# Expert block loop: weight-load schedule on the sync queue, and output-slot handshake between scatter and its writers

A Trainium2 kernel in raw Bass, reviewed for correctness before it was run.

## The reference

~~~python
import math
import jax, jax.numpy as jnp
from jax import lax
import numpy as np
D_MODEL = 1024
BATCH = 1
SEQ = 512
DEPTH = 1
D_RWKV = D_MODEL
RWKV_HEAD = 64
RWKV_HEADS = D_RWKV // RWKV_HEAD
LORA_W = 64
LORA_A = 64
LORA_G = 128
DECAY_SCALE = math.exp(-0.5)
GN_EPS = 64e-5
D_CONV = D_MODEL
CONV_WIDTH = 31
N_EXPERTS = 64
TOP_K = 8
N_GROUPS = 8
TOPK_GROUPS = 4
D_EXPERT = 256
D_SHARED = 256
ROUTED_SCALE = 2.5
MOE_BLOCK = 1024
N_BRANCH = 2
LN_EPS = 1e-5
RW_SPLITS = (D_RWKV, D_RWKV, D_RWKV, LORA_W, LORA_W, LORA_A, LORA_A, LORA_G)
RW_COLS = sum(RW_SPLITS)
P_TOTAL = RW_COLS + 2 * D_CONV + N_BRANCH * D_MODEL
kernel_name = "hybrid_rwkv7_conformer_moe_encoder"
def layer_norm(x, w=None, b=None, eps=LN_EPS):
    xf = x.astype(jnp.float32)
    mu = jnp.mean(xf, -1, keepdims=True)
    var = jnp.mean(jnp.square(xf - mu), -1, keepdims=True)
    y = (xf - mu) * lax.rsqrt(var + eps)
    if w is not None:
        y = y * w.astype(jnp.float32) + b.astype(jnp.float32)
    return y.astype(x.dtype)
def centred_shift(p, mu_prev, mu_next):
    p_prev = jnp.pad(p, ((0, 0), (1, 0), (0, 0)))[:, :-1]
    p_next = jnp.pad(p, ((0, 0), (0, 1), (0, 0)))[:, 1:]
    return p + mu_prev * (p_prev - p) + mu_next * (p_next - p)
def wkv7_scan(r, w, k, v, kk, a, reverse):
    B, S, H, N = r.shape
    xs = tuple(jnp.swapaxes(t, 0, 1) for t in (r, w, k, v, kk, a))
    def step(state, inp):
        r_t, w_t, k_t, v_t, kk_t, a_t = inp
        s_kk = jnp.einsum('bhvk,bhk->bhv', state, kk_t)
        new = (state * w_t[:, :, None, :]
               - s_kk[..., None] * (kk_t * a_t)[:, :, None, :]
               + v_t[..., None] * k_t[:, :, None, :])
        read = state if reverse else new
        return new, jnp.einsum('bhvk,bhk->bhv', read, r_t)
    _, ys = lax.scan(step, jnp.zeros((B, H, N, N), jnp.float32), xs, reverse=reverse)
    return jnp.swapaxes(ys, 0, 1)
def rwkv7_branch(p_rw, w0, w_up, a0, a_up, g_up, k_k, k_a, r_k, lnx_w, lnx_b):
    B, S, _ = p_rw.shape
    H, N = RWKV_HEADS, RWKV_HEAD
    f32 = jnp.float32
    idx = np.cumsum(RW_SPLITS)[:-1].tolist()
    r, k, v, wl_f, wl_b, al_f, al_b, gl = jnp.split(p_rw.astype(f32), idx, axis=-1)
    heads = lambda t: t.reshape(B, S, H, N)
    g = jax.nn.sigmoid(gl) @ g_up.astype(f32)
    kk = heads(k * k_k.astype(f32))
    kk = kk / jnp.maximum(jnp.linalg.norm(kk, axis=-1, keepdims=True), 1e-12)
    r_h, v_h = heads(r), heads(v)
    outs = []
    ks = []
    for d, (wl, al) in enumerate(((wl_f, al_f), (wl_b, al_b))):
        decay = jnp.exp(-DECAY_SCALE * jax.nn.sigmoid(w0[d].astype(f32) + jnp.tanh(wl) @ w_up[d].astype(f32)))
        a = jax.nn.sigmoid(a0[d].astype(f32) + al @ a_up[d].astype(f32))
        k_d = k * (1.0 + (a - 1.0) * k_a.astype(f32))
        ks.append(k_d)
        outs.append(wkv7_scan(r_h, heads(decay), heads(k_d), v_h, kk, heads(a), reverse=(d == 1)))
    y = outs[0] + outs[1]
    mu = jnp.mean(y, -1, keepdims=True)
    var = jnp.mean(jnp.square(y - mu), -1, keepdims=True)
    y = ((y - mu) * lax.rsqrt(var + GN_EPS)).reshape(B, S, D_RWKV) * lnx_w.astype(f32) + lnx_b.astype(f32)
    bonus = jnp.sum(r_h * heads(ks[0]) * r_k.astype(f32), -1, keepdims=True) * v_h
    return (y + bonus.reshape(B, S, D_RWKV)) * g
def conformer_conv_branch(p_conv, conv_w, conv_b, cnorm_w, cnorm_b, cpw_w, cpw_b):
    h_a, h_b = jnp.split(p_conv, 2, axis=-1)
    h = h_a * jax.nn.sigmoid(h_b)
    pad = CONV_WIDTH // 2
    h = lax.conv_general_dilated(h, conv_w[:, None, :].astype(h.dtype), window_strides=(1,),
                                 padding=[(pad, pad)], dimension_numbers=('NWC', 'WIO', 'NWC'),
                                 feature_group_count=D_CONV) + conv_b
    h = jax.nn.silu(layer_norm(h, cnorm_w, cnorm_b))
    return h @ cpw_w + cpw_b
def token_mix(u, w_in, shift_mu, w0, w_up, a0, a_up, g_up, k_k, k_a, r_k, lnx_w, lnx_b,
              conv_w, conv_b, cnorm_w, cnorm_b, cpw_w, cpw_b, gate_b, w_o):
    proj = u @ w_in
    p_rw, p_conv, p_gate = jnp.split(proj, [RW_COLS, RW_COLS + 2 * D_CONV], axis=-1)
    p_rw = centred_shift(p_rw, shift_mu[0], shift_mu[1])
    y_a = rwkv7_branch(p_rw, w0, w_up, a0, a_up, g_up, k_k, k_a, r_k, lnx_w, lnx_b).astype(u.dtype)
    y_b = conformer_conv_branch(p_conv, conv_w, conv_b, cnorm_w, cnorm_b, cpw_w, cpw_b)
    g_a, g_b = jnp.split(jax.nn.sigmoid(p_gate + gate_b.reshape(-1)), N_BRANCH, axis=-1)
    return (g_a * y_a + g_b * y_b) @ w_o
def moe_ffn(u, router_w, router_b, exp_gate, exp_up, exp_down, sh_gate, sh_up, sh_down):
    B, S, D = u.shape
    T = B * S
    f32 = jnp.float32
    ut = u.reshape(T, D)
    scores = jax.nn.sigmoid(ut.astype(f32) @ router_w.astype(f32))
    sel = scores + router_b.astype(f32)
    grp = sel.reshape(T, N_GROUPS, N_EXPERTS // N_GROUPS)
    grp_score = jnp.sum(lax.top_k(grp, 2)[0], -1)
    _, gidx = lax.top_k(grp_score, TOPK_GROUPS)
    rows = jnp.arange(T)[:, None]
    gmask = jnp.zeros((T, N_GROUPS), bool).at[rows, gidx].set(True)
    emask = jnp.repeat(gmask, N_EXPERTS // N_GROUPS, axis=1)
    _, eidx = lax.top_k(jnp.where(emask, sel, -jnp.inf), TOP_K)
    w_sel = jnp.take_along_axis(scores, eidx, axis=1)
    w_sel = w_sel / jnp.sum(w_sel, -1, keepdims=True) * ROUTED_SCALE
    gate = jnp.zeros((T, N_EXPERTS), f32).at[rows, eidx].set(w_sel)
    blk = math.gcd(T, MOE_BLOCK)
    def expert_block(args):
        ub, gb = args
        h = jax.nn.silu(jnp.einsum('td,edf->tef', ub, exp_gate)) * jnp.einsum('td,edf->tef', ub, exp_up)
        h = h * gb[..., None].astype(h.dtype)
        return jnp.einsum('tef,efd->td', h, exp_down)
    routed = lax.map(expert_block, (ut.reshape(T // blk, blk, D), gate.reshape(T // blk, blk, N_EXPERTS)))
    shared = (jax.nn.silu(ut @ sh_gate) * (ut @ sh_up)) @ sh_down
    return (routed.reshape(T, D).astype(u.dtype) + shared).reshape(B, S, D)
def setup_inputs(seed: int = 0) -> dict:
    key = jax.random.key(seed)
    ks = iter(jax.random.split(key, 48))
    L, D, E, F, Fs = DEPTH, D_MODEL, N_EXPERTS, D_EXPERT, D_SHARED
    beta = (8.0 * DEPTH) ** -0.25
    nrm = lambda shape, s: jax.random.normal(next(ks), shape, jnp.float32) * s
    uni = lambda shape, lo, hi: jax.random.uniform(next(ks), shape, jnp.float32, lo, hi)
    gain = lambda shape: 1.0 + nrm(shape, 0.05)
    return {
        "x": nrm((BATCH, SEQ, D), 1.0),
        "c": nrm((BATCH, D), 1.0),
        "ada_w": nrm((L, D, 6 * D), 0.5 * D ** -0.5),
        "ada_b": nrm((L, 6 * D), 0.02),
        "w_in": nrm((L, D, P_TOTAL), D ** -0.5),
        "shift_mu": uni((L, 2, RW_COLS), 0.0, 0.5),
        "w0": uni((L, 2, D_RWKV), -5.0, 1.0),
        "w_up": nrm((L, 2, LORA_W, D_RWKV), 0.1),
        "a0": nrm((L, 2, D_RWKV), 0.2),
        "a_up": nrm((L, 2, LORA_A, D_RWKV), 0.5 * LORA_A ** -0.5),
        "g_up": nrm((L, LORA_G, D_RWKV), LORA_G ** -0.5),
        "k_k": 0.85 + nrm((L, D_RWKV), 0.05),
        "k_a": gain((L, D_RWKV)),
        "r_k": nrm((L, RWKV_HEADS, RWKV_HEAD), 0.1),
        "lnx_w": gain((L, D_RWKV)),
        "lnx_b": nrm((L, D_RWKV), 0.02),
        "conv_w": nrm((L, CONV_WIDTH, D_CONV), CONV_WIDTH ** -0.5),
        "conv_b": nrm((L, D_CONV), 0.02),
        "cnorm_w": gain((L, D_CONV)),
        "cnorm_b": nrm((L, D_CONV), 0.02),
        "cpw_w": nrm((L, D_CONV, D), beta * D_CONV ** -0.5),
        "cpw_b": nrm((L, D), 0.02),
        "gate_b": nrm((L, N_BRANCH, D), 0.1),
        "w_o": nrm((L, D, D), beta * D ** -0.5),
        "ln1_w": gain((L, D)),
        "ln1_b": nrm((L, D), 0.02),
        "router_w": nrm((L, D, E), D ** -0.5),
        "router_b": nrm((L, E), 0.01),
        "exp_gate": nrm((L, E, D, F), D ** -0.5),
        "exp_up": nrm((L, E, D, F), D ** -0.5),
        "exp_down": nrm((L, E, F, D), beta * F ** -0.5),
        "sh_gate": nrm((L, D, Fs), D ** -0.5),
        "sh_up": nrm((L, D, Fs), D ** -0.5),
        "sh_down": nrm((L, Fs, D), beta * Fs ** -0.5),
        "ln2_w": gain((L, D)),
        "ln2_b": nrm((L, D), 0.02),
    }
def reference(x, c, ada_w, ada_b, w_in, shift_mu, w0, w_up, a0, a_up, g_up, k_k, k_a, r_k,
              lnx_w, lnx_b, conv_w, conv_b, cnorm_w, cnorm_b, cpw_w, cpw_b, gate_b, w_o,
              ln1_w, ln1_b, router_w, router_b, exp_gate, exp_up, exp_down,
              sh_gate, sh_up, sh_down, ln2_w, ln2_b):
    alpha = (2.0 * DEPTH) ** 0.25
    for l in range(DEPTH):
        mod = jax.nn.silu(c) @ ada_w[l] + ada_b[l]
        sh1, sc1, gt1, sh2, sc2, gt2 = jnp.split(mod[:, None, :], 6, axis=-1)
        u1 = layer_norm(x) * (1.0 + sc1) + sh1
        mix = token_mix(u1, w_in[l], shift_mu[l], w0[l], w_up[l], a0[l], a_up[l], g_up[l],
                        k_k[l], k_a[l], r_k[l], lnx_w[l], lnx_b[l], conv_w[l], conv_b[l],
                        cnorm_w[l], cnorm_b[l], cpw_w[l], cpw_b[l], gate_b[l], w_o[l])
        x = layer_norm(alpha * x + (1.0 + gt1) * mix, ln1_w[l], ln1_b[l])
        u2 = layer_norm(x) * (1.0 + sc2) + sh2
        ffn = moe_ffn(u2, router_w[l], router_b[l], exp_gate[l], exp_up[l], exp_down[l],
                      sh_gate[l], sh_up[l], sh_down[l])
        x = layer_norm(alpha * x + (1.0 + gt2) * ffn, ln2_w[l], ln2_b[l])
    return x
_drawn_inputs = setup_inputs
def setup_inputs(seed=0):
    import zlib
    import numpy as np
    out = dict(_drawn_inputs(seed))
    spreads = {}
    factors = {'lnx_b': 2.804, 'conv_b': 2.867, 'cnorm_b': 3.016, 'ln2_b': 2.943, 'cnorm_w': 2.823}
    for name, (base, spread) in spreads.items():
        noise = np.random.default_rng([zlib.crc32(name.encode()), seed]).standard_normal(out[name].shape)
        drawn = base * np.exp(spread * noise) if base else spread * noise
        out[name] = __import__('jax').numpy.asarray(drawn.astype(out[name].dtype))
    for name, factor in factors.items():
        out[name] = (out[name] * factor).astype(out[name].dtype)
    return out
~~~

## The kernel before

This version passed the check below.

Parts that the change does not touch are left out, as marked.

~~~python
from contextlib import ExitStack
import math
import concourse.bass as bass
from concourse import mybir
F32 = mybir.dt.float32
I32 = mybir.dt.int32
F32R = mybir.dt.float32r
ALU = mybir.AluOpType
ACT = mybir.ActivationFunctionType
AX_X = mybir.AxisListType.X
P = 128
T = 512
D = 1024
KC = D // P
TT = T // P
CW = 31
PAD = CW // 2
LN_EPS = 1e-5
RW_COLS = 3 * D + 4 * 64 + 128
MODS = 6
RW_TILES = RW_COLS // P
NPAR = 8
def hold(pool, sem, value, held):
    pool.wait_ge(sem, value)
    pool.sem_inc(held, 1)
class Chain:
    def __init__(self, eng, sem, held=None):
        self.eng, self.sem, self.n, self.trip, self.held = eng, sem, 0, 0, held
    def enter(self, trip, length):
# ... lines 30 to 44 left out
class Scope:
# ... lines 46 to 51 left out
    def sb(self, name, shape, dt=F32):
        return self.ctx.enter_context(self.nc.sbuf_tensor(f"{self.stage}_{name}", list(shape), dt))
    def ps(self, name, shape=(P, 512)):
        return self.ctx.enter_context(self.nc.psum_tensor(f"{self.stage}_{name}", list(shape), F32))
    def sem(self, name):
        self.sems.append(self.nc.alloc_semaphore(f"{self.stage}_{name}"))
        return self.sems[-1]
HD = 64
C = 64
LEVELS = 6
MASKS = {"mlow": (LEVELS - 1, C // 2), "mup": (LEVELS - 1, C // 2), "mg": (2, 2, C), "side": (2,), "eye": (C,),
         "sum64": (P,), "mean64": (P,), "cmask": (T,)}
def scan_masks(nc, g, ch, mlow, mup, mg):
    sum64, mean64, cmask = (g[n] for n in ("sum64", "mean64", "cmask"))
    def keep(ap, base, pattern, mult, op=ALU.is_ge):
        ch(nc.gpsimd.affine_select(out=ap, in_=ap, compare_op=op, fill=0.0, base=base, pattern=pattern,
                                   channel_multiplier=mult))
    def same_block(ap, b, lo_half=0, half=None):
        size = 2 * b if half is None else b
        keep(ap, -lo_half, [[-2 * b, P // (2 * b)], [0, 2 * b]], 1)
# ... lines 72 to 107 left out
N_COLS, N_PAR = 6, 7
def modulation_and_norm(nc, g, x, c, ada_w, ada_b, shift_mu, conv_w, conv_b, cnorm_w, cnorm_b, cpw_b, gate_b,
                        w0, a0, k_k, k_a, r_k, lnx_w, lnx_b, w_in):
    with ExitStack() as ctx:
        s = Scope(nc, ctx, "mod")
        GROUP = 512
        NG = 2 * D // GROUP
# ... lines 115 to 143 left out
        ROW_LOADS = 15
        BIAS_ROW = N_COLS * KC + 2 * RW_TILES
# ... lines 146 to 305 left out
RKV = ("r", "k", "v")
TILES = [(kind, i) for i in range(KC) for kind in ("hb", "ha")] \
# ... lines 308 to 310 left out
N_U = len(TILES)
TILES += [("cpw", n) for n in range(KC)]
RAW, SPLIT, BANKS_P, N_ST = 5, 4, 5, 4
MOD_AFTER = list(range(20, 44, 3))
# ... lines 315 to 334 left out
def projections_and_conv(nc, g, ada_w, ada_b, w_in, cpw_w, w_up, a_up):
    with ExitStack() as ctx:
        s = Scope(nc, ctx, "proj")
        N = len(TILES)
        quota, ends = tap_plan()
        E_CONV = ends[-1]
# ... lines 341 to 344 left out
        QRI, KB = [g["QRI0"], g["QRI1"]], [g["KB0"], g["KB1"]]
# ... lines 346 to 350 left out
        MG = 4 * D // KC
        MC = MG // P
# ... lines 353 to 371 left out
        S = {n: s.sem(n) for n in names}
# ... lines 373 to 643 left out
        def _(v):
# ... lines 645 to 651 left out
            def evict(n):
# ... lines 653 to 665 left out
                elif kind == "cpw":
                    v.wait_ge(S["tile_done"], n + 1)
                    nc.vector.scalar_tensor_tensor(wait_stored(v, n), src[:], cols[:, 3, i:i + 1], gb[:, i],
                                                   ALU.add, ALU.mult).then_inc(out, 1)
            def taps(count):
                for _ in range(count):
                    q, at = divmod(progress[0], 2 * CW)
# ... lines 673 to 760 left out
NCH = T // C
PAIRS = D // P
JOBS = 2 * PAIRS
DS = math.exp(-0.5)
GN_EPS = 64e-5
HALF_C = C // 2
QUAD = NCH // 2
STEPS = LEVELS - 1
N_BANKS = 4
HEADS = [slice(h * HD, (h + 1) * HD) for h in range(2)]
MID = 4 * C
BANKS_OF = {**{f"O{j}": 2 for j in range(1, STEPS + 1)}, "GB": 2, "GK": 2, "ZW": 2, "AC": 2, "PR": 2, "MV": 2, "TQ": 1, "TV": 1, "TK": 1,
            "TB": 1, "SS": 1, "VAR": 1, "MEAN": 1, "BO": 1, "G": 1}
OF_PAIR = ("TV", "SS", "VAR", "MEAN", "BO", "G")
BANK_ORDER = (("O1", 0), ("PR", -1), ("VAR", -4), ("TQ", 0), ("O2", 0), ("TV", 0), ("O3", 0), ("SS", 2), ("MV", 0), ("O4", 0),
# ... lines 776 to 804 left out
def rwkv(nc, g, w_up, a_up, g_up):
    plan = BankPlan()
    with ExitStack() as ctx:
# ... lines 808 to 821 left out
        GC = g["GC"]
        QRI, KB = [g["QRI0"], g["QRI1"]], [g["KB0"], g["KB1"]]
# ... lines 824 to 832 left out
        W, AC, RP = (s.sb(n, [P, NCH, 2, C]) for n in ("W", "AC", "RP"))
# ... lines 834 to 846 left out
        S = {n: s.sem(n) for n in names}
# ... lines 848 to 859 left out
        def pair(p, first=0):
            return first <= p < PAIRS
        def after(eng, sem, count):
            if count > 0:
                eng.wait_ge(sem, count)
        def banks(key):
            b, n, _ = plan.place[key]
# ... lines 867 to 924 left out
        def _(pool):
# ... lines 926 to 1031 left out
            for p in range(-2, PAIRS + 1):
                J = 2 * p
# ... lines 1034 to 1052 left out
        def _(pe):
# ... lines 1054 to 1139 left out
            def load_start(J):
# ... lines 1141 to 1143 left out
                pe.wait_ge(S["sx_ready"], J + 1)
                after(pe, S["tt_ready"], STEPS * J)
                for c in range(2):
                    for q, src in enumerate((T0s[J % 2], Tts[J % 2])):
# ... lines 1148 to 1194 left out
            def value_sums(J, at):
# ... lines 1196 to 1198 left out
                if at == 0:
                    wait_read(pe, "TK", J)
                    wait_read(pe, "TV", J - d)
                    wait_read(pe, "GK", J)
                    after(pe, S["y_full"], J)
                    if d == 0:
                        after(pe, S["y_read"], J // 2)
                else:
                    pe.wait_ge(S["ys_done"], 4 * J + 1)
                of_y, of_s = at, 1 - at
                for i in range(QUAD):
                    for h in range(2):
                        n, c = QUAD * h + i, 2 * i + of_y
                        cs, ks = slice(c * C, (c + 1) * C), HEADS[of_y]
                        ins = add(ybank[HEADS[h], cs], Vtm[ks, n], MKs[d][ks, n, 1], d == 0 and at == 0 and i == 0)
                    for h in range(2):
                        n, c = QUAD * h + i, 2 * i + of_s
                        if c == order(d)[NCH - 1]:
                            continue
                        cs, ks = slice(c * C, (c + 1) * C), HEADS[of_s]
                        ins = add(sbank[HEADS[h], cs], Kt[ks, n], Vtm[ks, n],
                                  at == 0 and i == (0 if order(d)[NCH - 1] != of_s else 1))
                ins.then_inc(S["ys_done"], 1)
            def applied_sums(J, at):
# ... lines 1223 to 1230 left out
                for i in range(QUAD):
                    for h in range(2):
                        n, m, c = QUAD * h + i, slot(h, i), 2 * i + of_y
                        cs, ks = slice(c * C, (c + 1) * C), HEADS[of_y]
                        ins = add(ybank[HEADS[h], cs], AC[ks, m, 1], RBs[d][ks, n, 0], False)
                    for h in range(2):
                        n, m, c = QUAD * h + i, slot(h, i), 2 * i + of_s
                        if c == order(d)[NCH - 1]:
                            continue
                        cs, ks = slice(c * C, (c + 1) * C), HEADS[of_s]
                        ins = add(sbank[HEADS[h], cs], RBs[d][ks, n, 1], AC[ks, m, 1], False)
                ins.then_inc(S["ys_done" if at == 0 else "s_full"], 1)
            def state(J, n):
                if not job(J):
                    return
                c = order(J % 2)[n]
                cs = slice(c * C, (c + 1) * C)
                if n == 1:
                    wait_read(pe, "PR", J)
                    pe.sem_inc(S["ys_done"], 1)
                pe.wait_ge(S["s_ready"], 7 * J + n)
                if n < NCH - 1:
# ... lines 1253 to 1259 left out
            for p in range(-2, PAIRS + 2):
                J = 2 * p
# ... lines 1262 to 1330 left out
        def _(act):
# ... lines 1332 to 1340 left out
            def tanh_parts(q):
# ... lines 1342 to 1349 left out
                wait_read(act, "ZW", q)
                act.sem_inc(S["th"], 1)
            def exps(q):
                if not job(q, 2):
# ... lines 1354 to 1402 left out
            def deviation_root(p):
                if pair(p):
                    after(act, S["scaled"], p)
                    now_read(nc.scalar.activation(rstd[:], wait_full(act, "VAR", 2 * p), ACT.Sqrt, bias=g["eps"][:, 1:2]), "VAR", 2 * p)
            def copy_applied(J):
# ... lines 1408 to 1436 left out
            def copy_k(J):
                if job(J):
                    o = wait_full(act, "TK", J)
                    after(act, S["ys_done"], 4 * J - 2)
                    now_read(nc.scalar.activation(Kt[:].rearrange("p (h i) t -> p h i t", h=2), by_head(o), ACT.Copy), "TK", J)
            def copy_v(J):
                if job(J):
                    o = wait_full(act, "TV", J)
                    after(act, S["ys_done"], 4 * J - 2)
                    if J >= 1:
                        wait_full(act, "MV", J - 1)
                    now_read(nc.scalar.activation(Vtm[:].rearrange("p (h i) t -> p h i t", h=2), by_head(o), ACT.Copy), "TV", J)
            def copy_bonus(p):
                if pair(p):
                    after(act, S["merged"], p - 2)
                    now_read(nc.scalar.activation(bon[p % 3][:], wait_full(act, "BO", 2 * p), ACT.Copy), "BO", 2 * p)
            def copy_gate(p):
                if pair(p):
                    after(act, S["merged"], p - 2)
                    now_read(nc.scalar.activation(gbuf[p % 3][:], wait_full(act, "G", 2 * p), ACT.Copy), "G", 2 * p)
            for done in ("th", "exps"):
                act.sem_inc(S[done], 2)
            for done in ("kk_done", "kk_sq"):
                act.sem_inc(S[done], 1)
            for p in range(-2, PAIRS + 2):
                J = 2 * p
# ... lines 1463 to 1510 left out
        def _(v):
            ch = Chain(v, S["vchain"])
            v.sem_inc(S["kk_rn"], 4)
            v.sem_inc(S["scanned"], 2)
            def norm_floor(p):
                if pair(p, 1):
                    wait_read(v, "SS", 2 * p)
                    ch.mark(nc.vector.tensor_scalar(nrm[:], nrm[:], 1e-12, None, ALU.max))
            def norm_inverse(p, quarter):
                if pair(p, 1):
                    ch.wait()
                    cs = slice(quarter * P, (quarter + 1) * P)
                    nc.vector.reciprocal(nrm[:, cs], nrm[:, cs]).then_inc(S["kk_rn"], 1)
            def inverse_deviation(p, quarter):
                if pair(p):
                    wait_read(v, "VAR", 2 * p)
                    cs = slice(quarter * P, (quarter + 1) * P)
                    ch.mark(nc.vector.reciprocal(rstd[:, cs], rstd[:, cs]))
            def scan(q):
                if job(q, 2):
                    v.wait_ge(S["logw"], q + 1)
                    v.wait_ge(S["exps"], q)
                    r = slice(None) if q % 2 == 0 else slice(None, None, -1)
                    nc.vector.tensor_tensor_scan(Ls[:, r], cmask[:], lw[:, r], 0.0, ALU.mult, ALU.add).then_inc(S["scanned"], 1)
            def read_by(ins, of, q):
                if of == "keys":
                    now_read(ins, "GB", q)
            def start_of(q):
                if job(q):
                    o = wait_full(v, "GB", q)[:, :, 0:MID].rearrange("p h (b t) -> p h b t", b=2)
                    to = T0s[q % 2][:].rearrange("p (b h i) t -> p h b (i t)", b=2, h=2)
                    after(v, S["t_full"], STEPS * (q - 2) + 1)
                    ins = nc.vector.tensor_tensor(to, o, rep(rep(mz[q % 2][:].rearrange("p a b t -> p (a b t)"), 2), 2), ALU.mult).then_inc(S["e0_done"], 1)
                    read_by(ins, "start", q)
# ... lines 1545 to 1549 left out
            def b_keys(q):
                if job(q):
                    o = wait_full(v, "GB", q)[:, :, MID:].rearrange("p h (i t) -> p h i t", i=QUAD)
                    after(v, S["s_full"], 7 * (q - 2) + 1)
                    ins = nc.vector.tensor_tensor(RBs[q % 2][:, :, 0].rearrange("p (h i) t -> p h i t", h=2), o,
                                                  rep(rep(mg[:, q % 2, 1], QUAD), 2), ALU.mult)
# ... lines 1556 to 1565 left out
            def mask(J, j):
                if job(J):
                    o = wait_full(v, f"O{j}", J)
                    if j == 1:
                        after(v, S["t_full"], STEPS * J)
                    now_read(nc.vector.tensor_tensor(flat(U[:]).rearrange("p (n t) -> p n t", n=NCH),
                                                     middle(o).rearrange("p (n t) -> p n t", n=NCH),
# ... lines 1573 to 1580 left out
            def read_states(J):
# ... lines 1582 to 1584 left out
                o = wait_full(v, "PR", J)
                after(v, S["y_full"], J)
                for a in range(2):
                    ins = nc.vector.tensor_tensor(RP[:, :, a].rearrange("p (i b) t -> p b i t", b=2),
# ... lines 1589 to 1596 left out
            def centre(p):
                if pair(p):
                    o = wait_full(v, "MEAN", 2 * p)
                    now_read(nc.vector.tensor_tensor(yf[p % 2][:], yf[p % 2][:], o, ALU.subtract), "MEAN", 2 * p)
                    wait_read(v, "MEAN", 2 * p)
                    v.sem_inc(S["cent"], 1)
            def merge(p, part):
                if not pair(p):
                    return
                ch.wait()
                if part == 0:
                    after(v, S["merged"], p)
                    nc.vector.tensor_tensor(yn[:], yf[p % 2][:], rstd[:], ALU.mult).then_inc(S["scaled"], 1)
                elif part == 1:
# ... lines 1611 to 1620 left out
            for p in range(-2, PAIRS + 3):
                J = 2 * p
# ... lines 1623 to 1669 left out
E = 64
F_EXP = 256
GROUPS, PER_GROUP = 8, 8
TOP_GROUPS, TOP_K = 4, 8
ROUTED_SCALE = 2.5
ALPHA = 2.0 ** 0.25
BF16 = mybir.dt.bfloat16
MAX_BLOCKS = (T * TOP_K - E) // P + E
SLOTS = 2
TRIPS = (MAX_BLOCKS - 1) // 2
OVER = MAX_BLOCKS - E + 3
NBT = E + OVER
BIG = 1e30
NO_ROW = 65536
GRP, GCOLS = 3, 4
FIRST_OWN, OWN = 7, 4
ON_PE = 5
def row_of(vec):
    return vec.partition_broadcast(P)
def mix_and_route(nc, g, x, w_o, ln1_w, ln1_b, router_w, router_b, sh_gate, sh_up, sh_down):
    with ExitStack() as ctx:
# ... lines 1691 to 1712 left out
        A = s.sb("A", [P, TT, E])
# ... lines 1714 to 1726 left out
        M = s.sb("M", [E, OVER])
# ... lines 1728 to 1757 left out
        def _(pool):
# ... lines 1759 to 1772 left out
            for n, step in ((0, 1), (GCOLS, TOP_K)):
                nc.gpsimd.iota(cols[:, :, n], pattern=[[0, TT]], base=0, channel_multiplier=step,
                               allow_small_or_imprecise_dtypes=True).then_inc(cols_set, 1)
                nc.gpsimd.iota(cols[:, :, n + 1], pattern=[[step * P, TT]], base=0, channel_multiplier=0,
                               allow_small_or_imprecise_dtypes=True).then_inc(cols_set, 1)
                nc.gpsimd.memset(cols[:, :, n + 2], -float(NO_ROW)).then_inc(cols_set, 1)
            pool.wait_ge(cols_set, 7)
            nc.gpsimd.tensor_copy(g["place"][:], place[:]).then_inc(consts, 1)
            for q in range(SLOTS):
                nc.gpsimd.tensor_copy(g["rhs"][:, q], cols[:]).then_inc(consts, 1)
            for t in range(TT):
# ... lines 1784 to 1788 left out
        def _(pe):
# ... lines 1790 to 1821 left out
            for w in range(2):
                shared_up(0, w)
            pe.wait_ge(consts, 4 + SLOTS)
            pe.wait_ge(a_ready, TT)
            for t in range(TT):
# ... lines 1827 to 1853 left out
        def _(v):
# ... lines 1855 to 1867 left out
            for t in range(TT):
                v.wait_ge(mixed, t + 1)
                for h in range(2):
                    hs_ = slice(h * 512, (h + 1) * 512)
                    nc.vector.tensor_tensor(tmp[:, hs_], bank[2 * t + h][:], rows[:, 0, hs_], ALU.mult).then_inc(mix_read, 1)
                v.wait_ge(mix_read, 2 * t + 2)
# ... lines 1874 to 1885 left out
            v.wait_ge(rt_in, 32)
            v.wait_ge(consts, 4 + SLOTS)
            for t in range(TT):
                v.wait_ge(score, t + 1)
# ... lines 1890 to 1902 left out
                ch(nc.vector.tensor_scalar(A[:, t], er[:, t], -2e38, None, ALU.is_lt))
                v.sem_inc(a_ready, 1)
                ch(nc.vector.tensor_tensor(wgt[:, t], sc[:, t], A[:, t], ALU.mult))
                ch(nc.vector.tensor_reduce(ws[:, t:t + 1], wgt[:, t], AX_X, ALU.add))
# ... lines 1907 to 1919 left out
            ch(nc.vector.tensor_reduce(nb[:], cnt[:], AX_X, ALU.add))
            v.sem_inc(nb_ready, 1)
            for t in range(TT):
                v.wait_ge(pos_done, TT)
# ... lines 1924 to 1937 left out
            ch(nc.vector.tensor_scalar(nbr[:], ones[0:E], nb[:], None, ALU.mult))
            v.sem_inc(m_ready, 1)
            shared_product(1)
            v.wait_ge(eb_done, 1)
# ... lines 1942 to 1945 left out
def moe(nc, g, exp_gate, exp_up, exp_down, ln2_w, ln2_b):
    with ExitStack() as ctx:
        s = Scope(nc, ctx, "moe")
        raw = [s.sb(f"raw{p}", [P, 2, KC, F_EXP]) for p in range(SLOTS)]
        w_hi = [s.sb(f"w_hi{p}", [P, KC, 2, F_EXP], F32R) for p in range(SLOTS)]
        w_lo = [s.sb(f"w_lo{p}", [P, KC, 2, F_EXP], F32R) for p in range(SLOTS)]
        wd = [s.sb(f"wd{p}", [P, 2, D]) for p in range(SLOTS)]
        xg = [s.sb(f"xg{p}", [P, D]) for p in range(SLOTS)]
        x_hi, x_lo = (s.sb(n, [P, KC, P], F32R) for n in ("x_hi", "x_lo"))
        S_ = s.sb("S", [P, TT, P], BF16)
        pos = s.sb("pos", [P, TT])
        hs, hm = s.sb("hs", [P, F_EXP]), s.sb("hm", [P, F_EXP])
        hT = s.sb("hT", [P, 2, P])
        y = [s.sb(f"y{p}", [P, D]) for p in range(SLOTS)]
        val = s.sb("val", [P, NBT, GRP])
        idx = [s.sb(f"idx{p}", [P, 1], I32) for p in range(SLOTS)]
        sidx = [s.sb(f"sidx{p}", [P, 1], I32) for p in range(SLOTS)]
        pH = s.ps("pH")
        pX = [s.ps(f"pX{h}") for h in range(2)]
        pY = [s.ps(f"pY{h}") for h in range(2)]
        pT, pI = s.ps("pT"), s.ps("pI")
        g_in, u_in, d_in, gathered, scattered, y_free = ([s.sem(f"{n}{p}") for p in range(SLOTS)] for n in (
            "g_in", "u_in", "d_in", "gathered", "scattered", "y_free"))
        (s_built, i_done, i_ready, x_zero, x_turned, x_high, x_split, w_high, w_split, h_done, silu_done, hm_done,
         h_turned, h_read, d_done, y0_read, y1_read, dch, held, rows_in) = (s.sem(n) for n in (
             "s_built i_done i_ready x_zero x_turned x_high x_split w_high w_split h_done silu_done hm_done "
             "h_turned h_read d_done y0_read y1_read dch held rows_in").split())
        block = ctx.enter_context(nc.Block())
        def count(eng):
            return eng.value_load(g["table"][0:1, NBT:NBT + 1], min_val=E - 1, max_val=MAX_BLOCKS - 1)
        def expert(eng, b):
            return bass.ds(eng.value_load(g["table"][0:1, bass.ds(b, 1)], min_val=0, max_val=E - 1), 1)
        def blocks(eng, first, body, last):
            m = count(eng)
            first()
            with eng.Fori(0, TRIPS) as i:
                with eng.If(2 * i + 1 < m):
                    body(2 * i + 1, 1, i)
                    body(2 * i + 2, 0, i + 1)
            half = m // 2
            last(2 * half + 1, half)
            return half + 1
        @block.sync
        def _(sp):
            def load_up(b, p, e):
                sp.dma_start(raw[p][:, 0], exp_gate[0, e].rearrange("a (p k) f -> p (a k) f", p=P)).then_inc(g_in[p], 16)
                sp.dma_start(raw[p][:, 1], exp_up[0, e].rearrange("a (p k) f -> p (a k) f", p=P)).then_inc(u_in[p], 16)
            def load_down(b, p, e):
                sp.dma_start(wd[p][:], exp_down[0, e].rearrange("a (p c) d -> p (a c) d", p=P)).then_inc(d_in[p], 16)
            for b in range(2):
                load_up(b, b, slice(b, b + 1))
                load_down(b, b, slice(b, b + 1))
            for n, vec in enumerate((g["mod"][0][5 * D:6 * D], ln2_w[0], ln2_b[0])):
                sp.dma_start(g["last_rows"][:, n], row_of(vec)).then_inc(rows_in, 16)
            m = count(sp)
            sp.wait_ge(w_split, 4)
            load_up(2, 0, slice(2, 3))
            def body(b, p, after):
                e, following = expert(sp, b), expert(sp, b + 1)
                sp.wait_ge(w_split, 4 * b)
                load_up(b + 1, 1 - p, following)
                sp.wait_ge(d_done, 2 * after)
                load_down(b, p, e)
            with sp.Fori(0, TRIPS) as i:
                with sp.If(2 * i + 1 < m):
                    body(2 * i + 2, 0, 2 * i + 1)
                    body(2 * i + 3, 1, 2 * i + 2)
            sp.wait_ge(rows_in, 48)
        @block.gpsimd
        def _(pool):
            def gather(b, q):
                hold(pool, i_ready, b + 1, held)
                pool.indirect_dma_start(out=xg[q][:], out_offset=None, in_=g["u2d"][:],
                                        in_offset=bass.IndirectOffsetOnAxis(ap=idx[q][:, 0:1], axis=0),
                                        bounds_check=T - 1, oob_is_err=False).then_inc(gathered[q], 16)
            def scatter(b, q, n):
                hold(pool, y0_read, b + 2, held)
                hold(pool, y1_read, b + 2, held)
                pool.indirect_dma_start(out=g["ybuf"][:], out_offset=bass.IndirectOffsetOnAxis(ap=sidx[q][:, 0:1], axis=0),
                                        in_=y[q][:], in_offset=None, bounds_check=T * TOP_K - 1, oob_is_err=False) \
                    .then_inc(scattered[q], 16)
                hold(pool, scattered[q], 16 * (n + 1), held)
                pool.sem_inc(y_free[q], 1)
            for q in range(SLOTS):
                nc.gpsimd.memset(xg[q][:], 0.0).then_inc(x_zero, 1)
            pool.wait_ge(x_zero, SLOTS)
            for q in range(SLOTS):
                gather(q, q)
            hold(pool, x_turned, 2, held)
            gather(2, 0)
            def first():
                hold(pool, x_turned, 4, held)
                gather(3, 1)
            def body(b, p, i):
                hold(pool, x_turned, 2 * b + 4, held)
                gather(b + 3, 1 - p)
                scatter(b - 1, 1 - p, i + (p - 1))
            def last(b, i):
                scatter(b - 1, 0, i)
                scatter(b, 1, i)
            half = blocks(pool, first, body, last)
            pool.wait_ge(gathered[0], 16 * (half + 1))
            pool.wait_ge(gathered[1], 16 * (half + 1))
            pool.wait_ge(g_in[0], 16 * (half + 1))
            pool.wait_ge(u_in[0], 16 * (half + 1))
        @block.tensor
        def _(pe):
            hm3 = hm[:].rearrange("t (p c) -> t c p", c=2)
            def indices(b, q):
                pe.wait_ge(s_built, b + 1)
                for t in range(TT):
                    ins = nc.tensor.matmul(pI[:, 0:GRP * GCOLS], S_[:, t], g["rhs"][:, q, t], start=(t == 0), stop=(t == TT - 1))
                ins.then_inc(i_done, 1)
            def turn_x(b, q, n):
                pe.wait_ge(gathered[q], 16 * (n + 1))
                x3 = xg[q][:].rearrange("t (p k) -> t k p", k=KC)
                for h in range(2):
                    for k in range(4):
                        ins = nc.tensor.transpose(pX[h][:, k * P:(k + 1) * P], x3[:, 4 * h + k], g["ident"][:])
                    ins.then_inc(x_turned, 1)
            def hidden(b, p):
                pe.wait_ge(x_split, 2 * b + 2)
                pe.wait_ge(hm_done, b + 1)
                for k in range(KC):
                    if k % 2 == 0:
                        pe.wait_ge(w_split, 4 * b + k // 2 + 1)
                    for n, (a, w) in enumerate(((x_hi, w_hi), (x_hi, w_lo), (x_lo, w_hi))):
                        ins = nc.tensor.matmul(pH[:], a[:, k], w[p][:, k].rearrange("p w f -> p (w f)"),
                                               start=(k == 0 and n == 0), stop=(k == KC - 1 and n == 2))
                ins.then_inc(h_done, 1)
            def down(b, q, n):
                pe.wait_ge(h_read, b + 1)
                pe.wait_ge(d_in[q], 16 * (n + 1))
                for h, used in ((0, y0_read), (1, y1_read)):
                    pe.wait_ge(used, b + 1)
                    for f in range(2):
                        ins = nc.tensor.matmul(pY[h][:], hT[:, f], wd[q][:, f, h * 512:(h + 1) * 512], start=(f == 0), stop=(f == 1))
                    ins.then_inc(d_done, 1)
            def turn_hidden(b):
                pe.wait_ge(hm_done, b + 2)
                for f in range(2):
                    ins = nc.tensor.transpose(pT[:, f * P:(f + 1) * P], hm3[:, f], g["ident"][:])
                ins.then_inc(h_turned, 1)
            for sem in (hm_done, y0_read, y1_read, *y_free):
                pe.sem_inc(sem, 1)
            for b in range(3):
                if b > 0:
                    pe.wait_ge(i_ready, b)
                indices(b, b % 2)
            turn_x(0, 0, 0)
            def first():
                hidden(0, 0)
                pe.wait_ge(i_ready, 3)
                indices(3, 1)
                turn_x(1, 1, 0)
                turn_hidden(0)
            def body(b, p, i):
                hidden(b, p)
                pe.wait_ge(i_ready, b + 3)
                indices(b + 3, 1 - p)
                turn_x(b + 1, 1 - p, i + p)
                down(b - 1, 1 - p, i + (p - 1))
                turn_hidden(b)
            def last(b, i):
# ... lines 2110 to 2112 left out
                down(b, 1, i)
            blocks(pe, first, body, last)
        @block.scalar
        def _(act):
            def high(b, p, n):
                act.wait_ge(g_in[p], 16 * (n + 1))
                act.wait_ge(u_in[p], 16 * (n + 1))
                for c in range(4):
                    ks = slice(2 * c, 2 * c + 2)
                    nc.scalar.activation(w_hi[p][:, ks].rearrange("p k w f -> p w k f"), raw[p][:, :, ks], ACT.Copy) \
                       .then_inc(w_high, 1)
            def read_x(b):
                for h in range(2):
                    act.wait_ge(x_turned, 2 * b + h + 1)
                    nc.scalar.activation(x_hi[:, 4 * h:4 * h + 4], pX[h][:].rearrange("p (k t) -> p k t", k=4), ACT.Copy) \
                       .then_inc(x_high, 1)
            def silu(b):
                act.wait_ge(h_done, b + 1)
                nc.scalar.activation(hs[:], pH[:, 0:F_EXP], ACT.Silu).then_inc(silu_done, 1)
            def read_hidden(b):
                act.wait_ge(h_turned, b + 1)
                nc.scalar.activation(hT[:], pT[:, 0:2 * P].rearrange("p (f t) -> p f t", f=2), ACT.Copy).then_inc(h_read, 1)
            def read_y(b, q, n):
                act.wait_ge(d_done, 2 * b + 1)
                act.wait_ge(i_ready, b + 1)
                act.wait_ge(y_free[q], n + 1)
                nc.scalar.activation(y[q][:, 0:512], pY[0][:], ACT.Copy, scale=val[:, bass.ds(b, 1), 2]).then_inc(y0_read, 1)
            high(0, 0, 0)
            read_x(0)
            def first():
                high(1, 1, 0)
                silu(0)
                read_x(1)
                read_hidden(0)
            def body(b, p, i):
                high(b + 1, 1 - p, i + p)
                silu(b)
                read_x(b + 1)
                read_y(b - 1, 1 - p, i + (p - 1))
                read_hidden(b)
            def last(b, i):
                silu(b)
                read_y(b - 1, 0, i)
                read_hidden(b)
                read_y(b, 1, i)
            blocks(act, first, body, last)
        @block.vector
        def _(v):
            ch = Chain(v, dch)
            def match(b, q):
                e = expert(v, b)
                ch.mark(nc.vector.tensor_copy(g["rhs"][:, q, :, FIRST_OWN:FIRST_OWN + OWN], g["own"][:, e].rearrange("p a t c -> p (a t) c")))
                ch(nc.vector.tensor_scalar(pos[:], g["pos"][:, e].rearrange("p a t -> p (a t)"),
# ... lines 2166 to 2172 left out
            def rows(b, q):
                v.wait_ge(i_done, b + 1)
                ch(nc.vector.tensor_reduce(val[:, bass.ds(b, 1)].rearrange("p a c -> p (a c)"), pI[:, 0:GRP * GCOLS].rearrange("p (a c) -> p a c", a=GRP), AX_X, ALU.add))
                nc.vector.tensor_scalar(idx[q][:], val[:, bass.ds(b, 1), 0], float(NO_ROW), None, ALU.add).then_inc(i_ready, 1)
            def low(b, p):
                for c in range(4):
                    ks = slice(2 * c, 2 * c + 2)
                    v.wait_ge(w_high, 4 * b + c + 1)
                    nc.vector.tensor_tensor(w_lo[p][:, ks].rearrange("p k w f -> p w k f"), raw[p][:, :, ks],
                                            w_hi[p][:, ks].rearrange("p k w f -> p w k f").bitcast(F32), ALU.subtract) \
                      .then_inc(w_split, 1)
            def x_low(b):
                for h in range(2):
                    v.wait_ge(x_high, 2 * b + h + 1)
                    nc.vector.tensor_tensor(x_lo[:, 4 * h:4 * h + 4], pX[h][:].rearrange("p (k t) -> p k t", k=4),
                                            x_hi[:, 4 * h:4 * h + 4].bitcast(F32), ALU.subtract).then_inc(x_split, 1)
            def product(b):
                v.wait_ge(silu_done, b + 1)
                nc.vector.tensor_tensor(hm[:], hs[:], pH[:, F_EXP:2 * F_EXP], ALU.mult).then_inc(hm_done, 1)
            def read_y(b, q, n):
                v.wait_ge(y_free[q], n + 1)
                v.wait_ge(d_done, 2 * b + 2)
                ch.mark(nc.vector.tensor_scalar(sidx[q][:], val[:, bass.ds(b, 1), 1], float(NO_ROW), None, ALU.add))
                nc.vector.tensor_scalar(y[q][:, 512:D], pY[1][:], val[:, bass.ds(b, 1), 2], None, ALU.mult).then_inc(y1_read, 1)
            for b in range(2):
                match(b, b)
                rows(b, b)
            match(2, 0)
            low(0, 0)
            x_low(0)
            rows(2, 0)
            def first():
                match(3, 1)
                low(1, 1)
                product(0)
                x_low(1)
                rows(3, 1)
            def body(b, p, i):
                ch.enter(b - 1, 7)
                match(b + 3, 1 - p)
# ... lines 2213 to 2219 left out
            def last(b, i):
# ... lines 2221 to 2223 left out
                read_y(b, 1, i)
                v.wait_ge(y1_read, b + 2)
            blocks(v, first, body, last)
            v.wait_ge(rows_in, 48)
            nc.vector.tensor_scalar(g["last_rows"][:, 0], g["last_rows"][:, 0], 1.0, None, ALU.add)
def last_norm(nc, g, out):
    with ExitStack() as ctx:
        s = Scope(nc, ctx, "last")
        rows = g["last_rows"]
# ... lines 2233 to 2278 left out
        def _(v):
            ch = Chain(v, dve)
            for t in range(TT):
# ... lines 2282 to 2287 left out
                for h in range(2):
                    v.wait_ge(summed, 2 * t + h + 1)
                    hs = slice(h * 512, (h + 1) * 512)
                    ch.mark(nc.vector.tensor_tensor(acc[:, t, hs], acc[:, t, hs], bank[2 * t + h][:], ALU.add))
                ch.wait()
# ... lines 2293 to 2319 left out
_INS = """x c ada_w ada_b w_in shift_mu w0 w_up a0 a_up g_up k_k k_a r_k lnx_w lnx_b conv_w conv_b cnorm_w
cnorm_b cpw_w cpw_b gate_b w_o ln1_w ln1_b router_w router_b exp_gate exp_up exp_down sh_gate sh_up sh_down
ln2_w ln2_b""".split()
def hybrid_encoder_layer(nc, a, out):
    with ExitStack() as ctx:
        ctx.enter_context(nc.allow_non_contiguous_dma("columns of parameters"))
        def sb(name, shape, dt=F32):
            return ctx.enter_context(nc.sbuf_tensor(name, shape, dt))
# ... lines 2328 to 2335 left out
        for name, shape in (("mod", (1, MODS * D)), ("rkv", (3, KC, P, T)), ("lora", (3, P, T)), ("gate", (2, KC, P, T)),
                            ("yb", (KC, P, T)), ("u2d", (T, D)), ("ybuf", (T * TOP_K, D))):
            g[name] = nc.dram_tensor(f"scratch_{name}", shape, F32, kind="Internal").ap()
        with ExitStack() as until_scan:
            for name, shape in MASKS.items():
                g[name] = until_scan.enter_context(nc.sbuf_tensor(name, [P, *shape], F32))
            for name, shape in (("cols", (N_COLS, KC)), ("mu", (3, RW_TILES)), ("cwT", (KC, CW)), ("par", (PAIRS, NPAR)),
                                ("lnx", (2, PAIRS))):
                g[name] = until_scan.enter_context(nc.sbuf_tensor(name, [P, *shape], F32))
            constants(nc, g)
            for name, shape in (("pre", (2 * KC * 512,)), ("lo", (3, T)), ("inb0", (3, T)), ("wst0", (2, P)), ("GC", (4, NCH))):
                g[name] = until_scan.enter_context(nc.sbuf_tensor(name, [P, *shape], F32))
# ... lines 2348 to 2355 left out
            with ExitStack() as until_products:
                for name, n, dt in (("w", RAW, F32), ("w_hi", SPLIT, F32R), ("w_lo", SPLIT, F32R)):
                    g[name] = until_products.enter_context(nc.sbuf_tensor(name, [P, n, KC, P], dt))
                for name in ("u_hi", "u_lo"):
                    g[name] = until_products.enter_context(nc.sbuf_tensor(name, [P, KC, T], F32R))
# ... lines 2361 to 2369 left out
        g["place"] = sb("place", [P, P], BF16)
        g["rhs"] = sb("rhs", [P, SLOTS, TT, GRP * GCOLS], BF16)
        g["table"] = sb("table", [1, NBT + 2], I32)
        g["c0"] = sb("c0", [P, NBT])
# ... lines 2374 to 2378 left out
def kernel(**inputs):
    import numpy as _np
    import concourse.bacc as _bacc
    from concourse.bass_utils import run_bass_kernel_spmd as _run
    nc = _bacc.Bacc("TRN2", target_bir_lowering=False, num_devices=1)
    arrays, args = {}, {}
    for name in _INS:
        arr = _np.ascontiguousarray(inputs[name])
        arrays[f"in_{name}"] = arr
        args[name] = nc.dram_tensor(f"in_{name}", arr.shape, mybir.dt.from_np(arr.dtype), kind="ExternalInput").ap()
    out = nc.dram_tensor("out", (1, T, D), F32, kind="ExternalOutput").ap()
# ... lines 2390 to 2393 left out
~~~

## The change

The sync engine's weight loads become one uniform loop. Each step fetches the gate and up weights two blocks ahead, then the down weights of the current block, so no block is loaded beyond those that are computed. The `y_free` semaphores go away. A first scatter with out-of-range rows primes `scattered`, and the two writers of `y` wait on the scatter's own completion, so the Pool queue no longer stalls after each scatter. `d_done` is primed with 4 so that the waits of the first two blocks follow the same formula.

~~~diff
--- before.py
+++ after.py
@@ -1963,10 +1963,10 @@
         pH = s.ps("pH")
         pX = [s.ps(f"pX{h}") for h in range(2)]
         pY = [s.ps(f"pY{h}") for h in range(2)]
         pT, pI = s.ps("pT"), s.ps("pI")
-        g_in, u_in, d_in, gathered, scattered, y_free = ([s.sem(f"{n}{p}") for p in range(SLOTS)] for n in (
-            "g_in", "u_in", "d_in", "gathered", "scattered", "y_free"))
+        g_in, u_in, d_in, gathered, scattered = ([s.sem(f"{n}{p}") for p in range(SLOTS)] for n in (
+            "g_in", "u_in", "d_in", "gathered", "scattered"))
         (s_built, i_done, i_ready, x_zero, x_turned, x_high, x_split, w_high, w_split, h_done, silu_done, hm_done,
          h_turned, h_read, d_done, y0_read, y1_read, dch, held, rows_in) = (s.sem(n) for n in (
              "s_built i_done i_ready x_zero x_turned x_high x_split w_high w_split h_done silu_done hm_done "
              "h_turned h_read d_done y0_read y1_read dch held rows_in").split())
@@ -1993,24 +1993,26 @@
             def load_down(b, p, e):
                 sp.dma_start(wd[p][:], exp_down[0, e].rearrange("a (p c) d -> p (a c) d", p=P)).then_inc(d_in[p], 16)
             for b in range(2):
                 load_up(b, b, slice(b, b + 1))
-                load_down(b, b, slice(b, b + 1))
+            m = count(sp)
+            def body(b, p):
+                ahead, now = expert(sp, b + 2), expert(sp, b)
+                sp.wait_ge(w_split, 4 * b + 4)
+                load_up(b + 2, p, ahead)
+                sp.wait_ge(d_done, 2 * b + 2)
+                load_down(b, p, now)
+            with sp.Fori(0, TRIPS) as i:
+                with sp.If(2 * i + 1 < m):
+                    body(2 * i, 0)
+                    body(2 * i + 1, 1)
+            half = m // 2
+            for p in range(2):
+                b = 2 * half + p
+                sp.wait_ge(d_done, 2 * b + 2)
+                load_down(b, p, expert(sp, b))
             for n, vec in enumerate((g["mod"][0][5 * D:6 * D], ln2_w[0], ln2_b[0])):
                 sp.dma_start(g["last_rows"][:, n], row_of(vec)).then_inc(rows_in, 16)
-            m = count(sp)
-            sp.wait_ge(w_split, 4)
-            load_up(2, 0, slice(2, 3))
-            def body(b, p, after):
-                e, following = expert(sp, b), expert(sp, b + 1)
-                sp.wait_ge(w_split, 4 * b)
-                load_up(b + 1, 1 - p, following)
-                sp.wait_ge(d_done, 2 * after)
-                load_down(b, p, e)
-            with sp.Fori(0, TRIPS) as i:
-                with sp.If(2 * i + 1 < m):
-                    body(2 * i + 2, 0, 2 * i + 1)
-                    body(2 * i + 3, 1, 2 * i + 2)
             sp.wait_ge(rows_in, 48)
         @block.gpsimd
         def _(pool):
             def gather(b, q):
@@ -2020,18 +2022,21 @@
                                         bounds_check=T - 1, oob_is_err=False).then_inc(gathered[q], 16)
             def scatter(b, q, n):
                 hold(pool, y0_read, b + 2, held)
                 hold(pool, y1_read, b + 2, held)
+                put(q)
+            def put(q):
                 pool.indirect_dma_start(out=g["ybuf"][:], out_offset=bass.IndirectOffsetOnAxis(ap=sidx[q][:, 0:1], axis=0),
                                         in_=y[q][:], in_offset=None, bounds_check=T * TOP_K - 1, oob_is_err=False) \
                     .then_inc(scattered[q], 16)
-                hold(pool, scattered[q], 16 * (n + 1), held)
-                pool.sem_inc(y_free[q], 1)
             for q in range(SLOTS):
                 nc.gpsimd.memset(xg[q][:], 0.0).then_inc(x_zero, 1)
-            pool.wait_ge(x_zero, SLOTS)
+                nc.gpsimd.memset(sidx[q][:], NO_ROW).then_inc(x_zero, 1)
+            pool.wait_ge(x_zero, 2 * SLOTS)
             for q in range(SLOTS):
                 gather(q, q)
+            for q in range(SLOTS):
+                put(q)
             hold(pool, x_turned, 2, held)
             gather(2, 0)
             def first():
                 hold(pool, x_turned, 4, held)
@@ -2043,8 +2048,10 @@
             def last(b, i):
                 scatter(b - 1, 0, i)
                 scatter(b, 1, i)
             half = blocks(pool, first, body, last)
+            for q in range(SLOTS):
+                hold(pool, scattered[q], 16 * half + 16, held)
             pool.wait_ge(gathered[0], 16 * (half + 1))
             pool.wait_ge(gathered[1], 16 * (half + 1))
             pool.wait_ge(g_in[0], 16 * (half + 1))
             pool.wait_ge(u_in[0], 16 * (half + 1))
@@ -2085,10 +2092,11 @@
                 pe.wait_ge(hm_done, b + 2)
                 for f in range(2):
                     ins = nc.tensor.transpose(pT[:, f * P:(f + 1) * P], hm3[:, f], g["ident"][:])
                 ins.then_inc(h_turned, 1)
-            for sem in (hm_done, y0_read, y1_read, *y_free):
+            for sem in (hm_done, y0_read, y1_read):
                 pe.sem_inc(sem, 1)
+            pe.sem_inc(d_done, 4)
             for b in range(3):
                 if b > 0:
                     pe.wait_ge(i_ready, b)
                 indices(b, b % 2)
@@ -2132,11 +2140,11 @@
             def read_hidden(b):
                 act.wait_ge(h_turned, b + 1)
                 nc.scalar.activation(hT[:], pT[:, 0:2 * P].rearrange("p (f t) -> p f t", f=2), ACT.Copy).then_inc(h_read, 1)
             def read_y(b, q, n):
-                act.wait_ge(d_done, 2 * b + 1)
+                act.wait_ge(d_done, 2 * b + 5)
                 act.wait_ge(i_ready, b + 1)
-                act.wait_ge(y_free[q], n + 1)
+                act.wait_ge(scattered[q], 16 * n + 16)
                 nc.scalar.activation(y[q][:, 0:512], pY[0][:], ACT.Copy, scale=val[:, bass.ds(b, 1), 2]).then_inc(y0_read, 1)
             high(0, 0, 0)
             read_x(0)
             def first():
@@ -2189,10 +2197,10 @@
             def product(b):
                 v.wait_ge(silu_done, b + 1)
                 nc.vector.tensor_tensor(hm[:], hs[:], pH[:, F_EXP:2 * F_EXP], ALU.mult).then_inc(hm_done, 1)
             def read_y(b, q, n):
-                v.wait_ge(y_free[q], n + 1)
-                v.wait_ge(d_done, 2 * b + 2)
+                v.wait_ge(scattered[q], 16 * n + 16)
+                v.wait_ge(d_done, 2 * b + 6)
                 ch.mark(nc.vector.tensor_scalar(sidx[q][:], val[:, bass.ds(b, 1), 1], float(NO_ROW), None, ALU.add))
                 nc.vector.tensor_scalar(y[q][:, 512:D], pY[1][:], val[:, bass.ds(b, 1), 2], None, ALU.mult).then_inc(y1_read, 1)
             for b in range(2):
                 match(b, b)
~~~

## The check

The check is the build for the chip, then a run in the instruction-level simulator with its race detector on. The run must end, and the outputs must be finite and agree with the reference within bounds. The ways it can end:

A. it passes
B. a data race: two accesses to the same memory (SBUF, PSUM or DRAM) that nothing orders, a PSUM bank conflict among them
C. a semaphore race: a wait that different increments can meet, or an increment or clear that is not ordered with a wait and can change what the wait sees
D. deadlock or hang: instructions wait on each other for ever, whether the build finds the cycle, the simulator stops, or the run times out
E. NaN or inf turns up in an output or on the way
F. wrong values: finite, but they differ from the reference by more than the check allows
G. a read of memory that was never written or still holds another tile's data, or an access out of bounds
H. the build refuses the kernel: no space, an operand or instruction that the hardware rules do not allow, or a check of the builder such as low-precision accumulation
I. the chip stops the program with an error

## The review, before the run

Write h for `m // 2`. `If(2 * i + 1 < m)` holds for exactly h values of i for both parities of m (m=94 gives 47, m=93 gives 46). The computed blocks are 0..2h+1. `blocks()` returns `half + 1`, so the Pool variable `half` after the call is h+1.

**`y` and `sidx` slots.**
- `put(q)` gives `scattered[q]` 16, and scatter n follows only after `y0_read` and `y1_read` reach b+2.
- Both reads wait for `scattered[q]` at `16 * n + 16`. One slot therefore never has two scatters in flight, and the semaphore has one possible source per wait.
- Each slot has 1 + (h+1) scatters, which is 16(h+2). The final hold is `16 * half + 16` with `half` = h+1, also 16(h+2), so the last scatter is covered.

**Priming scatter.**
- `sidx` is set to 65536 and `x_zero` is awaited at `2 * SLOTS`, so every row exceeds `T * TOP_K - 1` and is dropped.
- It names `y[q]` as source before anything in this stage writes it. Nothing lands, but a strict simulator could object to the read.
- Scatters of the two slots may now overlap on `ybuf`. Valid rows should be distinct, so this is a race only if the detector treats an indirect write as the whole tensor.

**`d_done`.**
- The priming value is 4 and each `down` adds 2. ACT's `2 * b + 5` and DVE's `2 * b + 6` select the right half.
- The sync wait `2 * b + 2` means `down(b - 2)` is done, which is right for reusing `wd[p]`. Blocks 0 and 1 pass on the priming value alone.

**`raw` slots.** `w_split >= 4 * b + 4` means `low(b)` has finished. It waits on `w_high`, so both readers of `raw[p]` are done before `load_up(b + 2, p, ...)`.

**Progress inside the loop.** `high(b+1)` needs `load_up(b+1)`, issued in sync body b-1 after `low(b-1)`. `down(b-1)` needs `load_down(b-1)`, which waits for `down(b-3)` and, inside the loop, also for `low(b-1)`. There is no cycle. The two tail `load_down` calls bring `d_in` to h+1 per slot, which is what `last` consumes. `last_rows` is still covered by `rows_in` at 48.

**Drain at the end of Pool: least trust.** Three groups of waits follow `blocks`.
- Gathers per slot are 0, 2, then h more in slot 0 (likewise 1, 3, then h in slot 1), a total of h+2. The wait `16 * (half + 1)` is 16(h+2), which is exact.
- `g_in[0]` before the change: `load_up(0)`, `load_up(2)`, then `load_up(2i+4, 0)` h times, which is h+2 loads. The drain `pool.wait_ge(g_in[0], 16 * (half + 1))` matched it, because it covered the one surplus load.
- `g_in[0]` after the change: `load_up(0)`, then `load_up(2i+2, 0)` h times, which is h+1 loads. The tail loop issues only `load_down`. The semaphore stops at 16(h+1).
- The unchanged lines `pool.wait_ge(g_in[0], 16 * (half + 1))` and `pool.wait_ge(u_in[0], 16 * (half + 1))` still ask for 16(h+2). With m=94, 768 arrives and 784 is awaited.

Nothing else increments `g_in[0]` or `u_in[0]`. Pool therefore never leaves the block, and the stage cannot end. ACT's own waits top out at 16(h+1), so every other engine finishes and the stall appears only after the last block. The repair is to delete those two waits or lower them to `16 * half`.

Numerics, shapes and dtypes of the expert products are unchanged.

Chances: A 5%, B 7%, C 3%, D 74%, E 2%, F 1%, G 5%, H 2%, I 1%.

Forecast: D

## The result

The version read memory that it had not written, or went out of bounds.

~~~text
RuntimeError: Attempt to read data for sbuf tensor moe_y0 (id: 166) accessed memory that's potentially conflicting with
  - rwkv_fin1 (line 53, 
~~~

## The repair

A later version passed the same check. Against the failing version:

~~~diff
--- before.py
+++ after.py
@@ -2024,22 +2024,25 @@
                 hold(pool, y0_read, b + 2, held)
                 hold(pool, y1_read, b + 2, held)
                 put(q)
             def put(q):
                 pool.indirect_dma_start(out=g["ybuf"][:], out_offset=bass.IndirectOffsetOnAxis(ap=sidx[q][:, 0:1], axis=0),
                                         in_=y[q][:], in_offset=None, bounds_check=T * TOP_K - 1, oob_is_err=False) \
                     .then_inc(scattered[q], 16)
             for q in range(SLOTS):
                 nc.gpsimd.memset(xg[q][:], 0.0).then_inc(x_zero, 1)
-                nc.gpsimd.memset(sidx[q][:], NO_ROW).then_inc(x_zero, 1)
-            pool.wait_ge(x_zero, 2 * SLOTS)
+            pool.wait_ge(x_zero, SLOTS)
             for q in range(SLOTS):
                 gather(q, q)
+            for q in range(SLOTS):
+                nc.gpsimd.memset(sidx[q][:], NO_ROW).then_inc(x_zero, 1)
+                nc.gpsimd.memset(y[q][:], 0.0).then_inc(x_zero, 1)
+            pool.wait_ge(x_zero, 3 * SLOTS)
             for q in range(SLOTS):
                 put(q)
             hold(pool, x_turned, 2, held)
             gather(2, 0)
             def first():
                 hold(pool, x_turned, 4, held)
                 gather(3, 1)
             def body(b, p, i):
                 hold(pool, x_turned, 2 * b + 4, held)
@@ -2047,20 +2050,20 @@
                 scatter(b - 1, 1 - p, i + (p - 1))
             def last(b, i):
                 scatter(b - 1, 0, i)
                 scatter(b, 1, i)
             half = blocks(pool, first, body, last)
             for q in range(SLOTS):
                 hold(pool, scattered[q], 16 * half + 16, held)
             pool.wait_ge(gathered[0], 16 * (half + 1))
             pool.wait_ge(gathered[1], 16 * (half + 1))
-            pool.wait_ge(g_in[0], 16 * (half + 1))
-            pool.wait_ge(u_in[0], 16 * (half + 1))
+            pool.wait_ge(g_in[0], 16 * half)
+            pool.wait_ge(u_in[0], 16 * half)
         @block.tensor
         def _(pe):
             hm3 = hm[:].rearrange("t (p c) -> t c p", c=2)
             def indices(b, q):
                 pe.wait_ge(s_built, b + 1)
                 for t in range(TT):
                     ins = nc.tensor.matmul(pI[:, 0:GRP * GCOLS], S_[:, t], g["rhs"][:, q, t], start=(t == 0), stop=(t == TT - 1))
                 ins.then_inc(i_done, 1)
             def turn_x(b, q, n):
~~~

## Which parts matter

Each of these was run through the same check:

- only the part of the repair at lines 2033 to 2037 (from `nc.gpsimd.memset(sidx[q][:], NO_ROW).then_inc(x_zero, 1)`) of the failing version: deadlocked ("DeadlockException: Deadlock detected! / simulate(): machine quiescent with 5 timeline(s) still parked — deadlock: /   core 0 I-14905: parked on SemWait { wait: SyncWait { sync_type: semaphore, id: 100, ant_name: Some("moe_g_in0"), wait_mode: sem_ge_reg, wait_value: None, wait_reg: Some("Pool_tmp_14900") }, receive_overhead_ns: 8 }")
- only the part of the repair at lines 2056 to 2057 (from `pool.wait_ge(g_in[0], 16 * (half + 1))`) of the failing version: read memory that it had not written, or went out of bounds, as before

## Why

This version holds two independent faults. The one that strikes first is the priming scatter.

**The read.** After the two opening gathers, Pool runs `put(q)` for both slots. `put` issues an indirect DMA with `in_=y[q][:]`, the whole tile, as source. Up to that point Pool's instructions have written only `xg` and `sidx`, by `nc.gpsimd.memset(xg[q][:], 0.0)`, `nc.gpsimd.memset(sidx[q][:], NO_ROW)` and the gathers. Nothing has written `y`.

Nothing could have. The only writers of `y` are the two `read_y` functions, and both wait for `scattered[q]` at `16 * n + 16` before they write. Their first calls are `read_y(0, 0, 0)` and `read_y(1, 1, 0)`, so n is 0 and the wait is 16. Only the priming scatter supplies that 16. The design therefore puts a read of `y[q]` before its first write.

The SBUF bytes given to `moe_y0` had belonged to a tensor of an earlier stage. The simulator reports that the read is "potentially conflicting with" `rwkv_fin1`. Slot 0 is named because `put(0)` comes first.

All rows of `sidx` are 65536, above the bound `T * TOP_K - 1` = 4095. That decides where rows may land. It did not exempt the source from the check.

**The hang behind it.** In code order the sync engine issues `load_up` into slot 0 once before its loop and h times inside it, with h = `m // 2`. Its tail issues only `load_down`. `g_in[0]` and `u_in[0]` therefore stop at 16(h+1).

Pool reaches its drain after `last` and after the `scattered` holds. Its `half` is h+1, so `pool.wait_ge(g_in[0], 16 * (half + 1))` asks for 16(h+2). Nothing is left to supply the difference. The old schedule issued two loads into slot 0 before its loop, for block 0 and `load_up(2, 0, slice(2, 3))`, and h inside it, which made the count h+2; the last of them, for block 2h+2, was surplus. The change dropped that surplus load and kept the waits.

**What the runs decide.**
- The memset part alone ends in a deadlock with Pool parked on `moe_g_in0`. It removes the read complaint and exposes the hang.
- The drain part alone gives the same read failure.
- Both parts are needed, and together they pass.

In the memset part, the working lines are `nc.gpsimd.memset(y[q][:], 0.0).then_inc(x_zero, 1)` and the wait `pool.wait_ge(x_zero, 3 * SLOTS)`. They give `y` a defined value that is complete before `put`. The real writers still come after, since they wait for that scatter. The zeros reach no output row, because every row of that scatter is out of range. The lines thus make the read legal without changing the result. Moving the `sidx` memset behind the gathers looks unnecessary to the cure, but it was not run apart.

In the drain part, `16 * half` equals 16(h+1), exactly the loads issued. That is a cure.

The tool text is cut off after `rwkv_fin1 (line 53, `, so it does not show which instruction or engine made the read. The deadlock text counts five parked timelines and prints one, so where the other four stand is not shown.

## On a chip

By the code, the early read should do no lasting harm, since every row index is 65536 and the scatter uses `oob_is_err=False` with a bound of 4095; no chip run is shown. The second fault would hang a chip: Pool would wait for 16 increments that no instruction supplies, and the Trainium skill's page on debugging hangs lists an unsatisfiable semaphore wait as a cause.

## The review in hindsight

The review found the failing read and then let it go: "It names `y[q]` as source before anything in this stage writes it. Nothing lands, but a strict simulator could object to the read." It left open whether dropping the destination rows makes the source harmless to the check, and gave G 5%.

The code settled the order of read and write. `in_=y[q][:]` is the whole tile, and both writers of `y` wait on the very semaphore that this scatter raises, so the read always precedes the first write.

Its deadlock was real. The count of h+1 loads against a wait for h+2 is confirmed by the run of the memset part alone, which parked on `moe_g_in0`, and its proposed `16 * half` is the repair's own line.

Yet the question was which failure comes first. `put(q)` stands before the block loop and the drain stands after it. Setting the two suspicions in program order would have put the read ahead.

## What to carry to other kernels

When a handshake is primed with a dummy DMA, check its source as strictly as a real transfer's: the tile itself needs a completed write before the dummy, even if every destination row is out of range. Here the tile's writers waited on the dummy's own semaphore, so the read could only come first.

When a load schedule loses a prefetch, recount every wait on its semaphores, drains in other engines included. If two faults are suspected, place both in program order before saying which shows first; the part runs here show the earlier one hiding the later.
